# A change to a kernel

A Trainium2 kernel in raw Bass. Each change is traced through the code before it is run; then its result is given, and at the end why.

## The inputs

From the reference program:

~~~python
D_MODEL = 1024
BATCH = 1
SEQ = 512
DEPTH = 2
GRID_W = 64
CTX_LEN = 256
EPS = 1e-6
ROPE_BASE = 10000.0
Q_BLOCK = 128
NEG_INF = -1e30
A_HEADS = 4
A_NOPE = 128
A_ROPE = 64
A_V = 128
A_Q_RANK = 256
A_KV_RANK = 128
B_HEADS = 8
B_KV_HEADS = 2
B_HD = 64
WINDOW = 128
C_HEADS = 4
C_DK = 64
C_DV = 128
C_DECAY_RANK = 16
C_DECAY_TEMP = 16.0
C_CHUNK = 64
D_HEADS = 4
D_KV_HEADS = 2
D_HD = 128
N_BRANCH = 4
BRANCH_W = 512
D_FF = 4 * D_MODEL
A_COLS = A_Q_RANK + A_KV_RANK + A_ROPE
B_COLS = (B_HEADS + 2 * B_KV_HEADS) * B_HD
C_COLS = 2 * C_HEADS * C_DK + 2 * C_HEADS * C_DV + 2 * C_DECAY_RANK
D_COLS = (D_HEADS + 2 * D_KV_HEADS) * D_HD
GATE_COLS = N_BRANCH * D_MODEL
IN_SPLITS = (A_COLS, B_COLS, C_COLS, D_COLS, GATE_COLS)
IN_COLS = A_COLS + B_COLS + C_COLS + D_COLS + GATE_COLS
kernel_name = 'hybrid_parallel_mixer_flow_block'
_drawn_inputs = setup_inputs
def setup_inputs(seed: int = 0) -> dict:
    key = jax.random.key(seed)
    ks = jax.random.split(key, 24)
    f32 = jnp.float32
    L, D = DEPTH, D_MODEL
    def nrm(k, shape, scale):
        return jax.random.normal(k, shape, f32) * scale
    def gain(k, shape):
        return 1.0 + 0.05 * jax.random.normal(k, shape, f32)
    return {
        'x': nrm(ks[0], (BATCH, SEQ, D), 1.0),
        'c': nrm(ks[1], (BATCH, D), 1.0),
        'ctx': nrm(ks[2], (BATCH, CTX_LEN, D), 1.0),
        'c_ctx': nrm(ks[3], (D,), 1.0),
        'ada_w': nrm(ks[4], (L, D, 6 * D), 0.5 * D ** -0.5),
        'ada_b': nrm(ks[5], (L, 6 * D), 0.01),
        'norm1_w': gain(ks[6], (L, D)),
        'norm2_w': gain(ks[7], (L, D)),
        'w_in': nrm(ks[8], (L, D, IN_COLS), D ** -0.5),
        'mla_q_norm_w': gain(ks[9], (L, A_Q_RANK)),
        'mla_w_uq': nrm(ks[10], (L, A_Q_RANK, A_HEADS * (A_NOPE + A_ROPE)), A_Q_RANK ** -0.5),
        'mla_kv_norm_w': gain(ks[11], (L, A_KV_RANK)),
        'mla_w_ukv': nrm(ks[12], (L, A_KV_RANK, A_HEADS * (A_NOPE + A_V)), A_KV_RANK ** -0.5),
        'swa_sink': nrm(ks[13], (L, B_HEADS), 1.0),
        'gla_w_decay': nrm(ks[14], (L, 2, C_DECAY_RANK, C_HEADS * C_DK), C_DECAY_RANK ** -0.5),
        'gla_b_decay': nrm(ks[15], (L, 2, C_HEADS * C_DK), 0.01),
        'gla_norm_w': gain(ks[16], (L, C_DV)),
        'gqa_q_norm_w': gain(ks[17], (L, D_HD)),
        'gqa_k_norm_w': gain(ks[18], (L, D_HD)),
        'w_branch': nrm(ks[19], (L, N_BRANCH, BRANCH_W, D), BRANCH_W ** -0.5),
        'w_o': nrm(ks[20], (L, D, D), D ** -0.5),
        'mlp_w1': nrm(ks[21], (L, D, D_FF), D ** -0.5),
        'mlp_w2': nrm(ks[22], (L, D_FF, D), D_FF ** -0.5),
        'final_norm_w': gain(ks[23], (D,)),
    }
def setup_inputs(seed=0):
    import zlib
    import numpy as np
    out = dict(_drawn_inputs(seed))
    spreads = {}
    factors = {'norm1_w': 3.5,
     'mla_q_norm_w': 8.0,
     'mla_kv_norm_w': 8.0,
     'swa_sink': 64.0,
     'gla_b_decay': 8.0,
     'gla_norm_w': 7.152,
     'gqa_q_norm_w': 8.0,
     'gqa_k_norm_w': 8.0}
    for name, (base, spread) in spreads.items():
        noise = np.random.default_rng([zlib.crc32(name.encode()), seed]).standard_normal(out[name].shape)
        drawn = base * np.exp(spread * noise) if base else spread * noise
        out[name] = __import__('jax').numpy.asarray(drawn.astype(out[name].dtype))
    for name, factor in factors.items():
        out[name] = (out[name] * factor).astype(out[name].dtype)
    return out
~~~

## The kernel

This version passes the check below. Parts that the changes do not touch are left out, as marked.

~~~python
import numpy as np
import concourse.bass as bass
from concourse import mybir
from contextlib import ExitStack, contextmanager
P = 128
D_MODEL, SEQ, CTX, DEPTH, GRID_W = 1024, 512, 256, 2, 64
T = SEQ + CTX
KT = D_MODEL // P
NB, LB = T // P, SEQ // P
EPS, ROPE_BASE, NEG_INF = 1e-6, 10000.0, -1e30
A_HEADS, A_NOPE, A_ROPE, A_V, A_Q_RANK, A_KV_RANK = 4, 128, 64, 128, 256, 128
B_HEADS, B_KV, B_HD, WINDOW = 8, 2, 64, 128
B_GROUP = B_HEADS // B_KV
C_HEADS, C_DK, C_DV, C_RANK, C_TEMP = 4, 64, 128, 16, 16.0
# ... lines 15 to 20 left out
B0 = A0 + A_Q_RANK + A_KV_RANK + A_ROPE
# ... lines 22 to 29 left out
BRANCH_INDEX = {"A": 0, "B": 1, "C": 2, "D": 3}
ADA_TILES = 6 * D_MODEL // P
ADA_FIRST = 2 * KT
ADA_PER_GROUP = ADA_TILES // (D_FF // D_MODEL)
N_GATE = N_BRANCH * KT
MOD_SHIFT1, MOD_SCALE1, MOD_GATE1, MOD_SHIFT2, MOD_SCALE2, MOD_GATE2 = (KT * n for n in range(6))
# ... lines 36 to 42 stand in the diff
N_PROJ = {b: len(PROJ[b]) for b in BRANCHES}
LEVEL_GATES, WHOLE_GATES = 12, (1, 2)
LATER_GATES = ({"C": LEVEL_GATES + 5 * WHOLE_GATES[0], "A": 3, "B": 8, "D": 4},
               {"C": LEVEL_GATES + 5 * WHOLE_GATES[1], "A": 2, "B": 5, "D": 3})
FIRST_GATE = [{b: sum(n_gates[a] for a in BRANCHES[:n]) for n, b in enumerate(BRANCHES)} for n_gates in LATER_GATES]
COL, N_COLS = {}, 0
for _name, _n in (("ada_b", ADA_TILES), ("norm1", KT), ("norm2", KT), ("final", KT), ("a_q", 2), ("a_kv", 1),
                  ("c_norm", 1), ("d_q", 1), ("d_k", 1), ("c_bias", C_HEADS), ("sink", B_HEADS)):
# ... lines 51 to 53 left out
    def __init__(self, sem, unit=1, half=False, credit=0):
        self.sem, self.unit, self.half, self.credit = sem, unit, half, credit
# ... lines 56 to 60 left out
    def next(self, sig, n=1):
        if self.turn is None:
            self.taken[sig] = self.taken.get(sig, 0) + n
            return self.taken[sig] * sig.unit + sig.credit
        self.body[sig] = self.body.get(sig, 0) + n
        first = (self.taken.get(sig, 0) + self.body[sig]) * sig.unit + sig.credit
        return self.turn * (self.per_turn(sig) * sig.unit) + first
# ... lines 68 to 90 left out
    def next(self, slot, sig):
        free = self.last(slot)
        self.declared[sig] = self.declared.get(sig, 0) + 1
        self.held[slot] = (sig.sem, self.declared[sig] + sig.credit)
        return free
    def job_before_last(self, counts, x, sig):
        before = self.declared.get(sig, 0) + sig.credit - 1 + x
# ... lines 98 to 102 left out
def build(nc, w_ada, w8, w_gate, w_merge, xT, cvec, cols_d, small_d, wdec_d, tabs_d, const_d, glamask_d, winmask_d, out):
# ... lines 104 to 106 left out
    with ctx:
        ROW, N_ROWS = T * 4, 53
# ... lines 109 to 112 left out
        def at(name, shape, dt, offset):
            return nc.alloc_sbuf_tensor_at(name, [P] + shape, dt, offset=arena_at + offset)
        def rows(name, first, n, dt=f32):
            return at(name, [n, T], dt, first * ROW)
        R_X, R_H, R_M, R_Y, R_S = 0, KT, 3 * KT, 4 * KT, 5 * KT
        X = rows("X", R_X, KT)
# ... lines 119 to 124 left out
        XS = rows("XS", R_X, KT)
        SS = rows("SS", R_S, N_ROWS - R_S)
# ... lines 127 to 129 left out
        V = rows("V", R_X, 4)
# ... lines 131 to 140 left out
        for k in range(2):
            raw.append(at(f"raw{k}", [KT, P], f32, offset + k * KT * P * 4))
            wh.append(at(f"wh{k}", [KT, P], f32r, offset + (2 + 2 * k) * KT * P * 4))
            wl.append(at(f"wl{k}", [KT, P], f32r, offset + (3 + 2 * k) * KT * P * 4))
        offset += 6 * KT * P * 4
        ada_g_raw = [at(f"ada_g_raw{k}", [KT, P], f32, offset + k * D_MODEL * 4) for k in range(2)]
        offset += 2 * D_MODEL * 4
        mod_g_t = [at(f"mod_g_t{k}", [P], f32, offset + k * P * 4) for k in range(2)]
        offset += 2 * P * 4
        logits_out = at("logits_out", [T], f32, offset)
        offset += T * 4
# ... lines 152 to 158 stand in the diff
            return t
        ident_all, ones = const("ident", [P + 2]), const("ones", [P])
        ident, sel = ident_all[:, 0:P], ident_all[:, P:P + 2]
        cs_wide = const("cs_wide", [KT, 32])
        tab = const("tab", [2 * SEQ + P])
        glamask = const("glamask", [len(LEVELS), P])
        winmask = const("winmask", [2, P])
# ... lines 166 to 168 left out
        cv, cs = const("cv", [KT * 2]), const("cs", [KT * 2])
        epsc = const("epsc", [1])
        negmax, sums, sink_e = const("negmax", [4]), const("sums", [4]), const("sink_e", [4])
# ... lines 172 to 177 stand in the diff
        level_at = [slot[2][:, 0:SEQ], slot[2][:, SEQ:2 * SEQ]]
        level_ctx_at = [slot[3][:, 0:CTX], slot[3][:, CTX:2 * CTX]]
        later = slot[3][:, SEQ:2 * SEQ]
# ... lines 181 to 184 left out
        def sig(name, **kw):
            return Signal(ctx.enter_context(nc.semaphore(name)), **kw)
        raw_full = [sig(f"raw_full{k}", unit=16, half=True) for k in range(2)]
        ada_full = [sig(f"ada_full{k}", unit=16, half=True) for k in range(2)]
# ... lines 189 to 194 stand in the diff
        job_done = sig("job_done")
        logits_copied, logits_saved = sig("logits_copied"), sig("logits_saved", unit=16)
        logits_back = [sig(f"logits_back{k}", unit=16) for k in range(2)]
# ... lines 198 to 210 left out
        copied, r_read, tr_done = sig("copied"), sig("r_read"), sig("tr_done")
        normed, rot_done, rot_read, roped = sig("normed"), sig("rot_done"), sig("rot_read"), sig("roped")
# ... lines 213 to 228 left out
            return ((0, SEQ), (SEQ, T)) if n == T else ((0, SEQ),)
        def sides(n):
            return ((0, SEQ, 0), (SEQ, T, 1)) if n == T else ((0, SEQ, 0),)
# ... lines 232 to 237 stand in the diff
            tiles = []
            nq = queries(layer) // P
            if branch == "B":
                for g in range(B_KV):
                    for n in range(nq):
                        keys = [m for m in (n - 1, n, n + 1) if 0 <= m < LB] if n < LB else []
                        for j in range(B_GROUP):
                            tiles.append(dict(last=j == B_GROUP - 1, first=j == 0, g=g, j=j, n=n, keys=keys + list(range(LB, NB)),
                                              lat=len(keys), col=j * P, width=B_GROUP * P))
# ... lines 247 to 256 left out
            return C_HEADS if branch == "C" else sum(t["last"] for t in attention_tiles(branch, layer))
        def score_span(branch, tile):
            if branch == "B":
                return SEQ - tile["lat"] * P, T
            return (0, T) if len(tile["keys"]) == NB else (SEQ, T)
        def key_units(tile):
            n = len(tile["keys"])
# ... lines 264 to 282 left out
        EARLY = next(n for n, (kind, j) in enumerate(PROJ["C"]) if kind == "v")
        EARLY_COPIES = sum(kind != "r" for kind, _ in PROJ["C"][:EARLY])
        def decay_slot(h):
            return slot[0 if h else 1]
        LAG = 3
        EXP_AND_LN = "natural_log_exp_and_others"
        SCALE = {"A": (A_NOPE + A_ROPE) ** -0.5, "B": B_HD ** -0.5, "D": D_HD ** -0.5}
# ... lines 290 to 299 stand in the diff
        acc, qi, ki, kit = SS[:, 7, :], SS[:, 8, :], SS[:, 9, :], SS[:, 10, :]
        state = at("state", [NB, P], f32, (R_S + 11) * ROW)
        def level_buffer(n):
            return (n + 1) % 2
        QR, KN = XS[:, 3:5, :], [XS[:, 5, :], XS[:, 6, :], XS[:, 7, :], SS[:, 8, :]]
# ... lines 305 to 314 stand in the diff
        def output_parts(branch, tile, dst):
            if branch == "B":
                g, n = tile["g"], tile["n"]
                src = values_at[0:B_HD, 0:tile["width"]].rearrange("p (a o s) -> p o a s", o=2, s=P)
                return [(dst[odd * B_HD:(odd + 1) * B_HD, 2 * g:2 * g + 2, n * P:(n + 1) * P], src[:, odd, :, :]) for odd in range(2)]
            return [(dst[:, tile["h"], tile["q0"]:tile["q0"] + tile["width"]], values_at[:, 0:tile["width"]])]
# ... lines 321 to 328 left out
        def _(sp):
            def tile(src, dst, full, p, size):
                sp.dma_start(dst[p][:, 0:size, :], src).then_inc(full[p].sem, 16)
            for dst, src in ((cv[:, :], cvec), (cols[:, :, :], cols_d), (ident_all[:, :], const_d)):
                sp.dma_start(dst, src).then_inc(consts_in.sem, 16)
# ... lines 334 to 336 left out
            for c in range(FIRST_PIECES):
                for a in range(2):
                    src = w_ada[a * KT + 2 * c:a * KT + 2 * c + 2].rearrange("t p k n -> p t k n")
                    sp.dma_start(ada_first[c][:, 2 * a:2 * a + 2, :, :], src).then_inc(ada_first_full[c].sem, 16)
# ... lines 341 to 400 left out
        def _(pool):
# ... lines 402 to 407 left out
            def tables(b, layer):
                if b == "C":
                    pool.dma_start(tab[64:64 + 2 * C_RANK, 0:C_HEADS * P], wdec_d[layer]).then_inc(tab_in.sem, 16)
                else:
                    pool.dma_start(tab[:, :], tabs_d[1 if b == "D" else 0]).then_inc(tab_in.sem, 16)
                if b == "A":
                    pool.dma_start(w_small[:, :], small_d[layer]).then_inc(small_in.sem, 16)
            for layer in range(DEPTH):
                nq = queries(layer)
                if layer == 0:
                    for dst, src in ((glamask[:, :, :], glamask_d), (winmask[:, :, :], winmask_d)):
                        pool.dma_start(dst, src).then_inc(masks_in.sem, 16)
# ... lines 420 to 424 left out
                for b, after in zip(BRANCHES, BRANCHES[1:] + "M"):
                    if b == "C":
                        pool.wait_ge(copied.sem, w.next(copied, COPIES["C"] + (OTHER_COPIES if layer else 0)))
# ... lines 428 to 447 left out
        def _(pe):
# ... lines 449 to 451 left out
            def mm(dst, lhsT, rhs, start=True, stop=True):
                return pe.matmul(dst, lhsT, rhs, start=start, stop=stop)
# ... lines 454 to 473 left out
            def first_modulation(c):
                pe.wait_ge(*slots.next(2 + c // 2, mod_t_ready))
                pe.wait_ge(ada_first_full[c].sem, w.next(ada_first_full[c], 2))
                dst = slot[2 + c // 2][:, (c % 2) * SEQ:(c % 2 + 1) * SEQ].rearrange("p (a s) -> p a s", s=P)
# ... lines 478 to 481 left out
            def first_columns(c):
                pe.wait_ge(*slots.next(c // 2, mod_read))
                pe.wait_ge(mod_t_ready.sem, w.next(mod_t_ready))
                for t in range(4):
                    at = (c % 2) * SEQ + 2 * t
# ... lines 487 to 518 left out
            def ones_sum(where, src, n, release, first=True, last=True):
                if first:
                    pe.wait_ge(*slots.next(where, release))
                for lo, hi in chunks(n):
                    ins = mm(slot[where][:, lo:hi], ones[:, :], src[:, lo:hi], start=first, stop=last)
# ... lines 524 to 530 left out
            def later_gate(layer, g, part, first_k, end_k):
# ... lines 532 to 545 left out
                dst, lo, hi = (later[:, 0:SEQ], 0, SEQ) if part == 0 else (later[:, 0:CTX], SEQ, T)
# ... lines 547 to 604 left out
            def project(branch, nq):
                plan = PROJ[branch]
                for n in range(len(plan) + 1):
# ... lines 608 to 631 left out
                        ones_sum(beside, SQ["D"][(n - 1) % 2], nq if kind == "q" else T, ln_read).then_inc(sum_done.sem, 1)
                    elif branch == "A":
                        pe.wait_ge(squared.sem, w.next(squared))
                        if kind == "cq":
                            ones_sum(1, SQ["A"][j], nq, ln_read, j == 0, j == 1).then_inc(sum_done.sem, 1)
                        else:
                            ones_sum(3, SQ["A"][0], T, ln_read).then_inc(sum_done.sem, 1)
# ... lines 639 to 641 left out
            def branch_c(layer, nq):
                nc_q = nq // P
                pe.wait_ge(copied.sem, w.next(copied, COPIES["C"] - EARLY_COPIES))
                chain_begins()
                steps = later_steps("C", layer, C_HEADS * (len(LEVELS) + 1))
# ... lines 647 to 660 left out
                for h in range(C_HEADS):
# ... lines 662 to 665 left out
                    transposes("c0", slot[0], ki, NB, kt_copied).then_inc(kt_done.sem, 1)
# ... lines 667 to 707 left out
            def branch_a(nq):
# ... lines 709 to 714 left out
                for n, (kind, h) in enumerate(order):
                    where = 2 * (n % 2)
                    pe.wait_ge(*slots.next(f"c{where}", copied))
# ... lines 718 to 724 left out
                for h in range(A_HEADS):
                    where = 2 * (h % 2)
                    pe.wait_ge(*slots.next(f"c{where}", copied))
# ... lines 728 to 730 left out
                for n in range(NB):
                    where = 2 * (n % 2)
                    pe.wait_ge(*slots.next(f"c{where}", copied))
                    mm(slot[where][:, 0:A_HEADS * A_V], XS[:, 2, n * P:(n + 1) * P],
                       w_ukv[:, A_HEADS:2 * A_HEADS, :]).then_inc(proj_done.sem, 1)
                pe.wait_ge(copied.sem, w.next(copied, COPIES["A"]))
                for j in range(2):
                    chain_rotate(j, QR[:, j, :])
                pe.wait_ge(roped.sem, w.next(roped, 4))
                chain_over(("c0", "c2", ("rotated", 0), ("rotated", 1)))
            def attention(branch, layer):
# ... lines 742 to 746 left out
                for i in range(len(tiles) + LAG + 1):
                    if i < len(tiles):
                        tile = tiles[i]
                        out_s = slot[i % 2]
                        pe.wait_ge(*slots.next(f"c{i % 2}", exp_ready))
                        a, b = score_span(branch, tile)
                        n = tile["n"]
# ... lines 754 to 768 stand in the diff
                                if hi <= a:
                                    continue
                                if branch == "A":
                                    part = slice((h % 2) * A_ROPE, (h % 2 + 1) * A_ROPE)
                                    mm(out_s[:, lo:hi], QY[:, h, qs_], KN[h][:, lo:hi], start=True, stop=False)
                                    last = mm(out_s[:, lo:hi], QR[part, h // 2, qs_], KR[part, lo:hi], start=False, stop=True)
                                else:
                                    last = mm(out_s[:, lo:hi], QY[:, h, qs_], KD[:, h // (D_HEADS // D_KV), lo:hi])
# ... lines 777 to 779 left out
                    if i > LAG and tiles[i - LAG - 1]["last"]:
# ... lines 781 to 784 left out
                        for x, m in enumerate(tile["keys"]):
                            pt = PT[branch][:, x, 0:tile["width"]]
                            flags = dict(start=x == 0, stop=x == len(tile["keys"]) - 1)
# ... lines 788 to 848 left out
            for layer in range(DEPTH):
# ... lines 850 to 855 left out
                for b in BRANCHES:
                    if b in "BD":
                        pe.wait_ge(tab_in.sem, w.next(tab_in))
                    project(b, nq)
                    if b == "C":
# ... lines 861 to 868 stand in the diff
                    if b != "C":
                        attention(b, layer)
                    merge(b, layer, nq, outputs(b, layer))
# ... lines 872 to 876 left out
        def _(act):
# ... lines 878 to 880 left out
            def done(ins):
                ins.then_inc(act_own.sem, 1)
                act.wait_ge(act_own.sem, w.next(act_own))
            def high(n, p):
                act.wait_ge(raw_full[p].sem, w.next(raw_full[p]))
                size = SIZES[jobs[0] // N_JOBS][n]
                act.activation(wh[p][:, 0:size, :], raw[p][:, 0:size, :], ACT.Copy).then_inc(high_done.sem, 1)
# ... lines 888 to 901 left out
            def rsqrt(src, n, dim, rstd, sums_to_take=1):
                act.wait_ge(sum_done.sem, w.next(sum_done, sums_to_take))
                act.activation(rstd[:, 0:n], src[:, 0:n], ACT.Ln, scale=1.0 / dim, bias=epsc[:, 0:1]).then_inc(ln_read.sem, 1)
# ... lines 905 to 909 left out
            def later_out(layer, part):
# ... lines 911 to 917 left out
                dst, src = (logits_out[:, 0:SEQ], later[:, 0:SEQ]) if part == 0 else (logits_out[:, SEQ:T], later[:, 0:CTX])
                act.activation(dst, src, ACT.Copy).then_inc(logits_copied.sem, 1)
# ... lines 920 to 923 left out
            def later_ada_out(bank):
                g = kept[0]
                act.activation(mod_g_t[g % 2][:, :], bank[:, CTX:CTX + P], ACT.Copy).then_inc(ada_g_copied.sem, 1)
                if g > 0:
                    act.activation(mod[:, ADA_FIRST + g - 1, :], bank[:, CTX + P:CTX + P + 2], ACT.Copy).then_inc(column_read.sem, 1)
            def whole_out(layer, i, more):
# ... lines 930 to 933 left out
                act.activation(logits_out[:, 0:SEQ], level_at[i], ACT.Copy).then_inc(logits_copied.sem, 1)
                if layer == 0:
                    act.activation(logits_out[:, SEQ:T], beside[:, 0:CTX], ACT.Copy).then_inc(logits_copied.sem, 1)
# ... lines 937 to 943 left out
            def norm(n, gain, shift_at, first=False):
# ... lines 945 to 951 left out
                for k in range(KT):
# ... lines 953 to 960 left out
                    act.activation(Hh[:, k, 0:n], tmp[:, k % 2, 0:n], ACT.Copy).then_inc(h_high.sem, 1)
# ... lines 962 to 966 left out
            def project(branch, layer, nq):
                plan = PROJ[branch]
                def copy_out(n, kind, j, s):
                    nn = nq if kind in ("r", "q", "cq") else T
                    if kind == "r":
                        act.activation(QY[:, j, 0:nn], s[:, 0:nn], ACT.Sigmoid).then_inc(sil_ready.sem, 1)
                    elif kind == "misc":
                        act.activation(misc, s[:, 0:T], ACT.Copy).then_inc(copied.sem, 1)
                    elif branch == "C" and kind in "qk":
                        dst, scale = (qq, C_DK ** -0.5) if kind == "q" else (kk, 1.0)
                        for half in range(2):
                            for copy in range(2):
                                ins = act.activation(dst[copy * C_DK:(copy + 1) * C_DK, 2 * j + half, 0:nn],
                                                     s[half * C_DK:(half + 1) * C_DK, 0:nn], ACT.Copy, scale=scale)
                        ins.then_inc(copied.sem, 1)
                    elif kind == "v":
                        act.activation(VT[branch][j % 2], s[:, 0:T], ACT.Copy).then_inc(copied.sem, 1)
                    elif branch == "A":
                        if n == 2:
                            act.wait_ge(sum_done.sem, w.next(sum_done))
# ... lines 987 to 996 stand in the diff
                    if n < len(plan):
                        if plan[n][0] == "misc":
                            act.preload_act_table_set(EXP_AND_LN)
                        p = begin_job()
                        copy_out(n, plan[n][0], plan[n][1], slot[2 * p])
                    if branch == "C" and n == EARLY:
# ... lines 1003 to 1008 stand in the diff
                        act.wait_ge(tr_done.sem, w.next(tr_done))
                        dst = VB[:, :, :].rearrange("p a t -> p (a t)") if branch == "B" else V[:, j, :]
                        act.activation(dst, slot[beside][:, 0:T], ACT.Copy).then_inc(copied.sem, 1)
                    elif branch == "D":
# ... lines 1013 to 1018 stand in the diff
                if branch == "D":
                    act.wait_ge(normed.sem, w.next(normed, 2))
            def branch_c(layer, nq):
                f, b = slice(0, C_DK), slice(C_DK, P)
                hooks = len(LEVELS) + 1
                ends = later_ends("C", layer, C_HEADS * hooks)
# ... lines 1025 to 1033 left out
                def output_high(h):
                    act.wait_ge(y_full.sem, w.next(y_full))
                    act.activation(Yh[:, h, 0:nq], QY[:, h, 0:nq], ACT.Copy).then_inc(y_high.sem, 1)
# ... lines 1037 to 1040 left out
                for h in range(C_HEADS):
# ... lines 1042 to 1055 left out
                    for n, m in enumerate(LEVELS):
# ... lines 1057 to 1067 left out
                        if n == 0:
                            act.wait_ge(kt_done.sem, w.next(kt_done))
                            act.activation(kit, slot[0][:, 0:T], ACT.Copy).then_inc(kt_copied.sem, 1)
                        if n == 1:
                            act.wait_ge(lvl_done.sem, w.next(lvl_done))
                            ins = act.activation(acc[:, 0:SEQ], level_at[0], ACT.Copy)
                            if nq == T:
                                ins = act.activation(acc[:, SEQ:T], level_ctx_at[0], ACT.Copy)
                            ins.then_inc(acc_first.sem, 1)
# ... lines 1077 to 1086 left out
            def branch_a(nq):
                order = [("n", h) for h in range(A_HEADS)] + [("rope", j) for j in range(2)]
                for n, (kind, h) in enumerate(order):
                    act.wait_ge(proj_done.sem, w.next(proj_done))
                    act.activation(QY[:, h, 0:nq] if kind == "n" else QR[:, h, 0:nq], slot[2 * (n % 2)][:, 0:nq], ACT.Copy).then_inc(copied.sem, 1)
                act.wait_ge(normed.sem, w.next(normed, 3))
                for h in range(A_HEADS):
                    act.wait_ge(proj_done.sem, w.next(proj_done))
                    act.activation(KN[h], slot[2 * (h % 2)][:, 0:T], ACT.Copy).then_inc(copied.sem, 1)
                va = VA[:, :, :].rearrange("p a t -> p (a t)")
                for n in range(NB):
                    act.wait_ge(proj_done.sem, w.next(proj_done))
                    act.activation(va[:, n * SEQ:(n + 1) * SEQ], slot[2 * (n % 2)][:, 0:SEQ], ACT.Copy).then_inc(copied.sem, 1)
            def attention(branch, layer):
# ... lines 1101 to 1104 left out
                for i in range(len(tiles) + LAG + 2):
                    if i - 1 > LAG and tiles[i - LAG - 2]["last"]:
                        act.wait_ge(o_done.sem, w.next(o_done))
                        for hi_, ps in output_parts(branch, tiles[i - LAG - 2], Yh):
                            ins = act.activation(hi_, ps, ACT.Copy)
                        ins.then_inc(y_high.sem, 1)
                    if LAG < i <= len(tiles) + LAG:
                        tile = tiles[i - LAG - 1]
                        for lo, hi in key_units(tile):
                            act.wait_ge(prob_t.sem, w.next(prob_t))
                            act.activation(PT[branch][:, lo:hi, tile["col"]:tile["col"] + P],
                                           unit_bank(units)[:, 0:(hi - lo) * P].rearrange("p (b s) -> p b s", s=P), ACT.Copy).then_inc(pt_ready.sem, 1)
# ... lines 1117 to 1215 left out
        def _(dve):
# ... lines 1217 to 1257 left out
            def low_part(k, n):
                dve.wait_ge(h_high.sem, w.next(h_high))
                dve.tensor_tensor(Hl[:, k, 0:n], tmp[:, k % 2, 0:n], Hh[:, k, 0:n].bitcast(f32), ALU.subtract).then_inc(h_ready.sem, 1)
# ... lines 1261 to 1277 left out
            def first_norm(layer):
# ... lines 1279 to 1281 left out
                for c in range(FIRST_PIECES):
                    dve.wait_ge(ada_read.sem, w.next(ada_read, 4))
                    src = slot[2 + c // 2][:, (c % 2) * SEQ:(c % 2 + 1) * SEQ]
                    dve.tensor_copy(mod_t[:, c * SEQ:(c + 1) * SEQ], src).then_inc(mod_t_ready.sem, 1)
# ... lines 1286 to 1304 left out
            def rope(row, rotated_at, t, parts=P, src=None):
                src = row if src is None else src
# ... lines 1307 to 1311 left out
                dve.tensor_tensor(row[r, 0:SEQ], row[r, 0:SEQ], t[r, 0:SEQ], ALU.add).then_inc(roped.sem, 1)
            def decay_sums(layer, h):
# ... lines 1314 to 1321 left out
                for c in range(NB):
                    ins = dve.tensor_tensor_scan(cx[:, c, 1:P], ones[:, 0:P - 1], lc[:, c, 0:P - 1], 0.0, ALU.mult, ALU.add)
# ... lines 1324 to 1328 left out
                dve.tensor_tensor(diff[0].rearrange("p (b s) -> p b s", s=P), totb, cumy.rearrange("p (b s) -> p b s", s=P),
                                  ALU.subtract).then_inc(diff_ready.sem, 1)
            def project(branch, layer, nq):
                plan = PROJ[branch]
                for n in range(len(plan) + 1):
# ... lines 1334 to 1341 left out
                    if n > 0 and branch == "D" and plan[n - 1][0] in "qk":
                        kind, j = plan[n - 1]
                        nn = nq if kind == "q" else T
                        row = QY[:, j, 0:nn] if kind == "q" else KD[:, j, 0:nn]
                        dve.wait_ge(rstd_ready.sem, w.next(rstd_ready))
                        dve.scalar_tensor_tensor(out=row, in0=row, scalar=col(layer, "d_" + kind), in1=RSTD["D"][(n - 1) % 2][:, 0:nn],
                                                 op0=ALU.mult, op1=ALU.mult).then_inc(normed.sem, 1)
                    back = 2 if branch == "D" else 1
# ... lines 1350 to 1355 stand in the diff
                dve.wait_ge(r_read.sem, w.next(r_read, 4))
                hooks = len(LEVELS) + 1
                ends = later_ends("C", layer, C_HEADS * hooks)
# ... lines 1359 to 1378 left out
                def output_low(h):
                    dve.wait_ge(y_full.sem, w.next(y_full))
                    dve.wait_ge(y_high.sem, w.next(y_high))
                    dve.tensor_tensor(Yl[:, h, 0:nq], QY[:, h, 0:nq], Yh[:, h, 0:nq].bitcast(f32), ALU.subtract).then_inc(y_low.sem, 1)
                for h in range(C_HEADS):
                    if h > 0:
                        decay_sums(layer, h)
                    def difference(n):
# ... lines 1387 to 1389 left out
                        dve.tensor_tensor(diff[level_buffer(n)][:, 0:nq].rearrange("p (b s) -> p b s", s=2 * m),
                                          cumy[:, 0:nq].rearrange("p (b s) -> p b s", s=2 * m), mid, ALU.subtract).then_inc(diff_ready.sem, 1)
                    def overlay(n):
# ... lines 1393 to 1399 left out
                        ins = dve.copy_predicated(acc[:, 0:SEQ].rearrange("p (b s) -> p b s", s=P), mask.to_broadcast([P, LB, P]),
                                                  level_at[n % 2].rearrange("p (b s) -> p b s", s=P))
                        if nq == T:
                            ins = dve.copy_predicated(acc[:, SEQ:T].rearrange("p (b s) -> p b s", s=P), mask.to_broadcast([P, NB - LB, P]),
                                                      level_ctx_at[n % 2].rearrange("p (b s) -> p b s", s=P))
                        ins.then_inc(lvl_read.sem, 1)
# ... lines 1406 to 1419 left out
                    def state_step(step):
                        for part, order in orders:
                            src, dst = order[step], order[step + 1]
                            if step == 0:
                                ins = dve.tensor_copy(state[part, dst, :], ds[part, src, :])
                            else:
                                ins = dve.scalar_tensor_tensor(out=state[part, dst, :], in0=state[part, src, :], scalar=dec[part, src:src + 1],
# ... lines 1427 to 1485 left out
            def attention(branch, layer):
# ... lines 1487 to 1489 left out
                for i in range(len(tiles) + LAG + 2):
# ... lines 1491 to 1493 left out
                    if i < len(tiles):
# ... lines 1495 to 1499 left out
                        if branch == "B":
                            head = tile["g"] * B_GROUP + tile["j"]
                            ins = dve.tensor_scalar(negmax[:, s:s + 1], rowmax[:, s:s + 1], -SCALE[branch], nsink[:, head:head + 1], ALU.mult, ALU.min)
                        else:
                            ins = dve.tensor_scalar(negmax[:, s:s + 1], rowmax[:, s:s + 1], -SCALE[branch], None, ALU.mult)
# ... lines 1505 to 1517 left out
                    if i - 1 > LAG and tiles[i - LAG - 2]["last"]:
                        dve.wait_ge(y_high.sem, w.next(y_high))
                        for (lo_, ps), (hi_, _) in zip(output_parts(branch, tiles[i - LAG - 2], Yl), output_parts(branch, tiles[i - LAG - 2], Yh)):
                            ins = dve.tensor_tensor(lo_, ps, hi_.bitcast(f32), ALU.subtract)
# ... lines 1522 to 1590 left out
            def add_to_x(k, where, gate_at, n):
                for lo, hi, side in sides(n):
                    ins = dve.scalar_tensor_tensor(out=X[:, k, lo:hi], in0=slot[where][:, lo:hi], scalar=mod[:, gate_at + k, side:side + 1],
# ... lines 1594 to 1606 left out
            for layer in range(DEPTH):
# ... lines 1608 to 1620 left out
                if layer == 0:
                    dve.wait_ge(masks_in.sem, w.next(masks_in, 2))
# ... lines 1623 to 1635 left out
                for k in range(KT):
                    dve.wait_ge(m_high.sem, w.next(m_high))
                    dve.tensor_tensor(Ml[:, k, 0:nq], M[:, k, 0:nq], Mh[:, k, 0:nq].bitcast(f32), ALU.subtract).then_inc(m_low.sem, 1)
# ... lines 1639 to 1649 left out
def tiles_of(w, cols):
    k = w.shape[0]
    return np.ascontiguousarray(w[:, cols].reshape(k // P, P, len(cols) // P, P).transpose(2, 1, 0, 3))
# ... lines 1653 to 1667 left out
def kernel(x, c, ctx, c_ctx, ada_w, ada_b, norm1_w, norm2_w, w_in, mla_q_norm_w, mla_w_uq, mla_kv_norm_w, mla_w_ukv,
# ... lines 1669 to 1678 left out
    span = lambda start, n: np.arange(start, start + n)
    ada, w8, w_gate, w_merge, cols, small, wdec = [], [], [], [], [], [], []
    for l in range(DEPTH):
        ada.append(tiles_of(ada_w[l], span(0, 6 * D_MODEL)))
        zero = np.zeros((D_MODEL, P - A_ROPE - 2 * C_RANK), np.float32)
        misc = np.concatenate([w_in[l][:, span(A0 + A_Q_RANK + A_KV_RANK, A_ROPE)], w_in[l][:, span(C_LR, 2 * C_RANK)], zero], 1)
        w8 += [tiles_of(w_in[l], span(C_R, 512)), tiles_of(misc, span(0, P)), tiles_of(w_in[l], span(C_Q, 256)),
# ... lines 1686 to 1693 stand in the diff
            w8.append(tiles_of(mlp_w1[l], span(g * D_MODEL, D_MODEL)))
            w8.append(tiles_of(mlp_w2[l][g * D_MODEL:(g + 1) * D_MODEL], span(0, D_MODEL)))
        for b in BRANCHES:
            i = BRANCH_INDEX[b]
            w_gate.append(tiles_of(w_in[l], span(G0 + i * D_MODEL, D_MODEL)))
            w_merge.append(tiles_of(w_branch[l, i], span(0, D_MODEL)))
        per = lambda a: a.reshape(-1, P).T
        decay_bias = np.stack([np.concatenate([gla_b_decay[l, d, h * C_DK:(h + 1) * C_DK] for d in range(2)]) for h in range(C_HEADS)], 1)
        cols.append(np.concatenate([per(ada_b[l]), per(norm1_w[l]), per(norm2_w[l]), per(final_norm_w), per(mla_q_norm_w[l]),
# ... lines 1703 to 1733 left out
~~~

## The check

Each version is built for the chip and then run in the instruction-level simulator with its race detector on. The run must end, and the outputs must be finite and agree with the reference within bounds. A version can fail by a data race, a semaphore race, a deadlock, NaN or inf, wrong values, a read of memory that it has not written, or a refusal by the build. The simulator fills memory that was never written with NaN and refuses most reads of bytes that still belong to an earlier tile.

## Change 1, to the kernel above

~~~diff
--- before.py
+++ after.py
@@ -36,7 +36,7 @@
 PROJ = {
     "C": [("r", h) for h in range(4)] + [("misc", 0), ("q", 0), ("q", 1), ("k", 0), ("k", 1)] + [("v", h) for h in range(4)],
     "A": [("cq", 0), ("cq", 1), ("ckv", 0)],
-    "B": [("q", j) for j in range(4)] + [("k", 0), ("v", 0)],
+    "B": [("k", 0)] + [("q", j) for j in range(4)] + [("v", 0)],
     "D": [("q", j) for j in range(4)] + [("k", 0), ("k", 1), ("v", 0), ("v", 1)],
 }
 FIRST_PIECES = KT // 2
@@ -152,7 +152,9 @@
         ada_raw = ada_g_raw
         logits_in = [SS[:, 8 + k, :] for k in range(2)]
         cursor = [offset]
+        const_at = {}
         def const(name, shape):
+            const_at[name] = cursor[0]
             t = at(name, shape, f32, cursor[0])
             cursor[0] += (4 * int(np.prod(shape)) + 31) // 32 * 32
             assert cursor[0] <= arena_bytes
@@ -172,6 +174,8 @@
         rowmax, recip = const("rowmax", [4]), const("recip", [4])
         tot, dec = const("tot", [NB]), const("dec", [NB])
         nsink = const("nsink", [B_HEADS])
+        tab_offset = const_at["tab"]
+        ident_r, winmask_r = at("ident_r", [P], f32r, tab_offset), at("winmask_r", [2, P], f32r, tab_offset + P * 4)
         cos_t, sin_t, rot_t = tab[:, 0:SEQ], tab[:, SEQ:2 * SEQ], tab[:, 2 * SEQ:2 * SEQ + P]
         slot = [ctx.enter_context(nc.psum_tensor(f"slot{k}", [P, 1024], f32)) for k in range(4)]
         unit_at, values_at = [slot[2][:, 0:SEQ], slot[2][:, SEQ:2 * SEQ]], slot[3][:, 0:SEQ]
@@ -189,6 +193,7 @@
         ada_first_full = [sig(f"ada_first_full{c}", unit=16) for c in range(FIRST_PIECES)]
         x_first = [sig(f"x_first{k}", unit=16) for k in range(2)]
         masks_in = sig("masks_in", unit=16)
+        split_high, split_low, masks_split = sig("split_high"), sig("split_low"), sig("masks_split")
         ada_g_full = [sig(f"ada_g_full{k}", unit=16) for k in range(2)]
         ada_read = sig("ada_read")
         high_done, low_done = sig("high_done"), sig("low_done")
@@ -232,6 +237,7 @@
         def col(layer, name, k=0):
             return cols[:, layer, COL[name] + k:COL[name] + k + 1]
         COPIES = {b: sum({"r": 0, "v": 2}.get(kind, 1) for kind, _ in PROJ[b]) for b in BRANCHES}
+        B_SPLITS = sum(kind != "v" for kind, _ in PROJ["B"])
         COPIES["A"] += A_HEADS + A_HEADS // 2 + A_HEADS + NB
         OTHER_COPIES = sum(COPIES[b] for b in BRANCHES[1:])
         def attention_tiles(branch, layer):
@@ -290,10 +296,13 @@
         PB = {"A": [XS[:, k, :] for k in range(3)] + [SS[:, 9, :]], "B": [SS[:, 3 + k, :] for k in range(4)], "D": [SS[:, 3 + k, :] for k in range(4)]}
         PT = {"A": at("PT_A", [NB, SEQ], f32, (R_S + 4) * ROW), "B": at("PT_B", [NB, SEQ], f32, (R_S + 7) * ROW)}
         PT["D"] = PT["B"]
-        QB, KB = XS[:, 1:5, :], XS[:, 0, :]
+        QS = rows("QS", R_X, B_HEADS, f32r)
+        KS = [rows(f"KS{k}", R_S + k, 1, f32r) for k in range(3)] + [rows("KS3", R_S + 12, 1, f32r)]
+        K_HIGH, K_LOW = [KS[0][:, 0, :], KS[1][:, 0, :]], [KS[2][:, 0, :], KS[3][:, 0, :]]
+        QT = [SS[:, 3 + k, :] for k in range(3)]
         KD = at("KD", [2, T], f32, (R_X + 4) * ROW)
-        VT = {"C": [XS[:, 4, :], XS[:, 5, :]], "B": [XS[:, 6, :], XS[:, 6, :]], "D": [XS[:, 6, :], XS[:, 7, :]]}
-        VB = at("VB", [NB, P], f32, (R_X + 5) * ROW)
+        VT = {"C": [XS[:, 4, :], XS[:, 5, :]], "B": [SS[:, 6, :], SS[:, 6, :]], "D": [XS[:, 6, :], XS[:, 7, :]]}
+        VB = at("VB", [NB, P], f32, (R_S + 11) * ROW)
         la, cumx, cumy = SS[:, 0, :], SS[:, 1, :], SS[:, 2, :]
         diff, ee = [SS[:, 3, :], XS[:, 4, :]], [SS[:, 4, :], XS[:, 5, :]]
         ks, qs = [SS[:, 5, :], XS[:, 6, :]], [SS[:, 6, :], XS[:, 7, :]]
@@ -305,10 +314,10 @@
         KR = SS[:, 11, :]
         SQ = {"A": [SS[:, 9, :], SS[:, 10, :]], "D": [SS[:, 0, :], SS[:, 1, :]]}
         RSTD = {"A": [XS[:, 5, :], XS[:, 6, :]], "D": [SS[:, 2, :], SS[:, 3, :]]}
-        ROT = {"A": SS[:, 10, :], "B": SS[:, 11, :], "D": SS[:, 11, :]}
+        ROT = {"A": SS[:, 10, :], "B": SS[:, 7, :], "D": SS[:, 11, :]}
         def rotated(branch, kind, j):
             if branch == "B":
-                return QB[:, j, :] if kind == "q" else KB
+                return QT[(1 + j if kind == "q" else 0) % 3]
             return QY[:, j, :] if kind == "q" else KD[:, j, :]
         def flat1(ap):
             return ap.rearrange("p (a t) -> p a t", a=1)
@@ -754,15 +763,18 @@
                         qs_ = slice(n * P, (n + 1) * P)
                         if branch == "B":
                             g, j = tile["g"], tile["j"]
-                            part = slice(g * B_HD, (g + 1) * B_HD)
-                            q = QB[part, j, qs_]
-                            for x, m in enumerate(tile["keys"][:tile["lat"]]):
-                                dst = out_s[:, a + x * P:a + (x + 1) * P]
-                                edge = m != n
-                                mm(dst, q, KB[part, m * P:(m + 1) * P], start=True, stop=not edge)
-                                if edge:
-                                    mm(dst, ident[:, :], winmask[:, 0 if m < n else 1, :], start=False, stop=True)
-                            last = mm(out_s[:, SEQ:T], q, KB[part, SEQ:T])
+                            q = QS[:, 2 * j + g, qs_]
+                            near = tile["keys"][:tile["lat"]]
+                            edges = [m for m in near if m != n]
+                            if near:
+                                keys = slice(near[0] * P, (near[-1] + 1) * P)
+                                mm(out_s[:, a:SEQ], q, K_HIGH[g][:, keys], start=True, stop=False)
+                                mm(out_s[:, a:SEQ], q, K_LOW[g][:, keys], start=False, stop=False)
+                            for m in edges:
+                                dst = out_s[:, a + (m - near[0]) * P:a + (m - near[0] + 1) * P]
+                                mm(dst, ident_r[:, :], winmask_r[:, 0 if m < n else 1, :], start=False, stop=m == edges[-1])
+                            mm(out_s[:, SEQ:T], q, K_HIGH[g][:, SEQ:T], start=True, stop=False)
+                            last = mm(out_s[:, SEQ:T], q, K_LOW[g][:, SEQ:T], start=False, stop=True)
                         else:
                             h = tile["h"]
                             for lo, hi in ((0, SEQ), (SEQ, T)):
@@ -861,8 +873,9 @@
                         branch_c(layer, nq)
                     if b == "A":
                         branch_a(nq)
-                    if b == "B" and layer == 0:
-                        pe.wait_ge(masks_in.sem, w.next(masks_in, 2))
+                    if b == "B":
+                        pe.wait_ge(split_low.sem, w.next(split_low, B_SPLITS))
+                        pe.wait_ge(masks_split.sem, w.next(masks_split))
                     if b in "BD":
                         pe.wait_ge(copied.sem, w.next(copied, COPIES[b]))
                         pe.wait_ge(roped.sem, w.next(roped, sum(kind != "v" for kind, _ in PROJ[b])))
@@ -987,10 +1000,25 @@
                         act.activation(SQ["A"][n % 2][:, 0:nn], s[:, 0:nn], ACT.Square).then_inc(squared.sem, 1)
                         act.activation(XS[:, n, 0:nn], s[:, 0:nn], ACT.Copy).then_inc(copied.sem, 1)
                     elif branch == "B":
-                        act.activation(QB[:, j, 0:nn] if kind == "q" else KB[:, 0:nn], s[:, 0:nn], ACT.Copy).then_inc(copied.sem, 1)
+                        if n >= 3:
+                            act.wait_ge(split_low.sem, w.next(split_low))
+                        act.activation(rotated("B", kind, j)[:, 0:nn], s[:, 0:nn], ACT.Copy).then_inc(copied.sem, 1)
                     else:
                         act.activation(SQ["D"][n % 2][:, 0:nn], s[:, 0:nn], ACT.Square).then_inc(squared.sem, 1)
                         act.activation(QY[:, j, 0:nn] if kind == "q" else KD[:, j, 0:nn], s[:, 0:nn], ACT.Copy).then_inc(copied.sem, 1)
+                def split_into_high(kind, j):
+                    act.wait_ge(roped.sem, w.next(roped))
+                    src = rotated("B", kind, j)
+                    for g in range(B_KV):
+                        part = slice(g * B_HD, (g + 1) * B_HD)
+                        if kind == "q":
+                            ins = act.activation(QS[part, 2 * j + g, 0:nq], src[part, 0:nq], ACT.Copy)
+                        else:
+                            for copy in range(2):
+                                ins = act.activation(K_HIGH[g][copy * B_HD:(copy + 1) * B_HD, 0:T], src[part, 0:T], ACT.Copy)
+                    ins.then_inc(split_high.sem, 1)
+                if branch == "B":
+                    act.wait_ge(roped.sem, w.next(roped, 4 + (6 if layer else 0)))
                 if branch == "C":
                     act.preload_act_table(ACT.Sigmoid)
                 for n in range(len(plan) + 1):
@@ -1003,6 +1031,8 @@
                         decays(layer, 0)
                     if n == 0:
                         continue
+                    if branch == "B" and n >= 2 and plan[n - 2][0] in "qk":
+                        split_into_high(*plan[n - 2])
                     kind, j = plan[n - 1]
                     beside = 1 + 2 * ((n - 1) % 2)
                     if kind == "v":
@@ -1013,6 +1043,12 @@
                         if n > 2:
                             act.wait_ge(normed.sem, w.next(normed))
                         rsqrt(slot[beside], nq if kind == "q" else T, D_HD, RSTD["D"][(n - 1) % 2])
+                if branch == "B":
+                    if layer == 0:
+                        act.wait_ge(masks_in.sem, w.next(masks_in, 2))
+                    act.activation(ident_r[:, :], ident, ACT.Copy)
+                    act.activation(winmask_r[:, :, :], winmask[:, :, :], ACT.Copy).then_inc(masks_split.sem, 1)
+                    act.wait_ge(split_low.sem, w.next(split_low, B_SPLITS - 2))
                 if branch == "A":
                     rsqrt(slot[1], nq, A_Q_RANK, RSTD["A"][0], 1)
                     rsqrt(slot[3], T, A_KV_RANK, RSTD["A"][1], 1)
@@ -1350,6 +1386,21 @@
                     if branch in "BD" and n >= back and plan[n - back][0] in "qk":
                         rope(rotated(branch, *plan[n - back]), slot[1 + 2 * ((n - back) % 2)], ROT[branch])
                         dve.wait_ge(roped.sem, w.next(roped))
+                    if branch == "B" and n >= 2 and plan[n - 2][0] in "qk":
+                        split_into_low(nq, *plan[n - 2])
+            def split_into_low(nq, kind, j):
+                dve.wait_ge(split_high.sem, w.next(split_high))
+                src = rotated("B", kind, j)
+                for g in range(B_KV):
+                    part, other = slice(g * B_HD, (g + 1) * B_HD), slice((1 - g) * B_HD, (2 - g) * B_HD)
+                    if kind == "q":
+                        high = QS[part, 2 * j + g, 0:nq].bitcast(f32)
+                        ins = dve.tensor_tensor(QS[other, 2 * j + g, 0:nq], src[part, 0:nq], high, ALU.subtract)
+                    else:
+                        high = K_HIGH[g][part, 0:T].bitcast(f32)
+                        for copy in range(2):
+                            ins = dve.tensor_tensor(K_LOW[g][copy * B_HD:(copy + 1) * B_HD, 0:T], src[part, 0:T], high, ALU.subtract)
+                ins.then_inc(split_low.sem, 1)
             def branch_c(layer, nq):
                 f, b = slice(0, C_DK), slice(C_DK, P)
                 dve.wait_ge(copied.sem, w.next(copied, COPIES["C"] + (OTHER_COPIES if layer else 0)))
@@ -1686,8 +1737,9 @@
                tiles_of(w_in[l], span(C_K, 256)), tiles_of(w_in[l], span(C_V, 512))]
         w8.append(tiles_of(w_in[l], span(A0, A_Q_RANK + A_KV_RANK)))
         heads = [g * B_GROUP + j for j in range(B_GROUP) for g in range(B_KV)]
+        w8.append(tiles_of(w_in[l], span(B0 + B_HEADS * B_HD, B_KV * B_HD)))
         w8.append(tiles_of(w_in[l], np.concatenate([span(B0 + h * B_HD, B_HD) for h in heads])))
-        w8.append(tiles_of(w_in[l], span(B0 + B_HEADS * B_HD, 2 * B_KV * B_HD)))
+        w8.append(tiles_of(w_in[l], span(B0 + (B_HEADS + B_KV) * B_HD, B_KV * B_HD)))
         w8.append(tiles_of(w_in[l], span(D0, (D_HEADS + 2 * D_KV) * D_HD)))
         w8.append(tiles_of(w_o[l], span(0, D_MODEL)))
         for g in range(FF_GROUPS):
~~~

### Trace

1. Hunks in order.
- PROJ["B"] becomes k, q0..q3, v.
- `const_at` records byte offsets. `ident_r` and `winmask_r` (f32r) are laid over the start of `tab`.
- Three semaphores are added: `split_high`, `split_low`, `masks_split`. `B_SPLITS` counts five.
- `QS` takes XS rows 0-7 and `KS` takes SS rows 0, 1, 2, 12. `QT` takes SS 3-5, `VT["B"]` SS 6, `VB` row 11, ROT["B"] SS 7.
- PE scores use f32r operands: one wide high pass, one wide low pass, and mask adds at the edges.
- PE waits on `split_low` and `masks_split` instead of `masks_in`.
- ACT gains guarded copies, `split_into_high`, a `roped` skip and mask copies. DVE gains `split_into_low`.
- The host reorders the B weight tiles.

2. Host order against PROJ. The first tile is `span(B0 + 512, 128)`, the two kv heads for k. Next come 512 permuted columns, four q tiles with head g*4+j on partitions g*64. Last is `span(B0 + 640, 128)` for v. That makes 1+4+1 = 6 tiles, matching k, q0..q3, v.

3. Layout. One row is 768*4 = 3072 bytes, and S holds rows 0..12 since 53-40 = 13. KS3 at row 12 is inside. `PT["B"]` is 6*512*4 = 12288 bytes, rows 7-10. `VB` is 6*128*4 = 3072 bytes, row 11. During attention the live sets are QS in X 0-7, KS in S 0-2 and 12, PB in S 3-6, PT in 7-10, and VB in 11. These are disjoint.

4. Which projection scratch is later overwritten? QT (3-5) and VT (6) become PB, and ROT (7) becomes PT. ACT ends project with `split_low` for B_SPLITS-2 = 3, on top of two waits in the loop, so all five DVE split reads precede its attention work. VT is read by the PE transposes, whose `tr_done` ACT waits on. ROT is last read by the final rope, whose `roped` ACT also took.

5. QT rotation. k goes to QT[0], q0 to 1, q1 to 2, q2 to (1+2)%3 = 0, q3 to 1. At n=3 ACT waits for `split_low` 1 (k) before writing QT[0]. At n=4 it waits for 2 (q0) before QT[1]. n=5 is v, which takes an earlier branch and does not wait. The PE rotation read of k precedes `roped` for k, which precedes its split.

6. Split counts. The ACT loop runs n=0..6, and `n >= 2 and plan[n - 2][0] in "qk"` holds for n=2..6, plan[0..4], giving five `split_high`. DVE has the same condition: five `split_low`. PE waits for five. Per layer all three consumers advance by five.

7. ACT on `roped`. At layer 0 it skips 4, which matches PE's `w.next(roped, 4)` in branch_a, then takes 1 per split, reaching 9. Then D adds four q and two k, 6, and layer 1's A adds 4: the skip is 10, matching `4 + (6 if layer else 0)`. This assumes A before B before D, as the LATER_GATES order suggests; the BRANCHES line is left out.

8. Can the new waits form a cycle? DVE at n=1 ropes k. At n=2 it ropes q0, then waits for `split_high` of k. ACT at n=2 copies q1, then waits for `roped` of k, already given at DVE n=1. ACT n=3 waits for `split_low` of k, behind the rope of q0, which needs the PE rotation of q0 and so ACT's copy at n=1. A middle trip, n=4: ACT needs `split_low` of q0, given at DVE n=3 after `split_high` of q0 at ACT n=3. At n=6 ACT splits q3, roped at DVE n=5. Each edge points to an earlier trip or an earlier place in the same trip. DVE's lines 1334-1341 and begin_job are left out; DVE's rope at n sits at the same place among them as before.

9. Algebra. QS head 2j+g carries high on part g and `src - high` on the other part, so both halves are written for 0:nq. K_HIGH[g] carries the same high on both halves, and K_LOW[g] the same residue on both. A 128-deep contraction gives (qh+ql)·kh, and the second pass gives (qh+ql)·kl. That is the full product over 64 dimensions. Layer 1 reads only n < 4, inside nq=512; keys are written to T.

10. Operand rules. The Trainium skill's VectorE page warns about two SBUF inputs in different quadrants. `src[part]` and `high` both start at g*64, so they share one; only the output moves to the other half. Outputs are f32r rounded by ACT or DVE, as `Hh` and `Hl` are, and each score matmul has f32r on both sides. No stale half is read.

11. PSUM flags. n=1: near = 0,1,2, a = 512-384 = 128, start over 128:512, low accumulates, then masks at 128:256 and 384:512. n=0: near 0,1, a=256, mask for m=1 at 384:512. n=3: near 2,3, mask for m=2 at 256:384. Each near list has an edge, so a stop is always issued. Does the stop on a partial span matter? The PSUM page of the Trainium skill says last_mm behaves as 0x0. Context keys use the slot's second bank with their own start. For n=4,5 near is empty and only that bank is written; `score_span` then gives 512..768.

12. Mask copies. ident_r covers tab bytes 0-511 and winmask_r 512-1535, inside cos (0-2047). ACT writes them after taking the fifth B `roped`, so no B rope still reads cos. `rot_t`, at byte 4096, is untouched. winmask arrival is covered by `masks_in` 2 at layer 0, and PE waits for `masks_split` after the winmask copy. The ident copy precedes it on ACT's strict FIFO, so it too is covered. -1e30 stays finite.

13. Is the D table DMA into `tab[:, :]` held until PE has finished B scores? If the pool queue released it on the end of B's ropes, it would overwrite ident_r during attention. The waits before that call are in left-out lines 428-447. Nothing printed shows the pool waiting on a rope signal. This stays open and is the main risk.

14. Earlier owners of newly used rows. A's KN (XS 5-7, SS 8), QR (XS 3-4), PT_A (SS 4-7) and KR (row 11) are read by PE in A's attention. B's copies follow PE's B jobs, which PE issues after A. QS and KS writes follow `roped` of B, later still. Afterwards D's KD, VT and SQ writes follow D jobs, behind PE's B reads. Which earlier buffers lie on row 12 is not printed.

15. Copied counts. COPIES["B"] = 5+2 = 7; ACT gives five copies plus VT and VB. The splits use their own semaphore, so slot release numbers stay.

16. Weighing. No certain fault appears in printed lines. The riskiest new access is PE's read of `ident_r`/`winmask_r` in table space: its write side is closed by `pe.wait_ge(masks_split.sem, ...)`, while its release towards the D table lies in unseen pool lines. The QT reuse closes with `if n >= 3: act.wait_ge(split_low...)`. The forecast is a pass, with a data race on `tab` as the alternative.

Verdict before the run: it passes the check (chance of passing: 66 in 100).

### Result

The version passed the check. It also gave the right result on a Trainium2 chip.

## Why change 1 passed

A near version failed with a data race:

~~~text
RaceCondition: Single-core race (core 0)
READ(SS_61) without proper synchronization with prior op WRITE(SS_61) which is DVE instruction #514, but this READ is only synchronized with DVE instructions through #511.
Prior Instruction I-21651 : DVE TensorTensor wait:S[rot_read]>=4 out=[dt.float32@SS_61_set+2304:[[9984, 128], [1, 512]]] in=[dt.float32@SS_61_set+2304:[[9984, 128], [1, 512]], dt.float32@SS_61_set+5376:[[9984, 128], [1, 512]]] op=AluOpType.add  update:S[roped]++1
Current Instruction I-17625 : ACT Activation wait:S[roped]>=1 out=[dt.float32r@KS0_111_set:[[768, 64], [1, 768]]] in=[dt.float32@SS_61_set+2304:[[9984, 64], [1, 768]], 0, 1, 0] func=ActivationFunctionType.Copy 
~~~

From that version to this one:

~~~diff
--- before.py
+++ after.py
@@ -1018,4 +1018,6 @@
                                 ins = act.activation(K_HIGH[g][copy * B_HD:(copy + 1) * B_HD, 0:T], src[part, 0:T], ACT.Copy)
                     ins.then_inc(split_high.sem, 1)
+                if branch == "B":
+                    act.wait_ge(roped.sem, w.next(roped, 4 + (6 if layer else 0)))
                 if branch == "C":
                     act.preload_act_table(ACT.Sigmoid)
~~~

The place most easily broken is the cumulative count on `roped`. DVE raises it in A's ropes too, but before this change ACT never waited on it. The new `split_into_high` calls `act.wait_ge(roped.sem, w.next(roped))`, and `w.next` counts only what ACT itself has taken. Without a skip, the first such wait asks for 1, which A's ropes have already met.

The near version shows this. Its message has ACT reading SS row 3 (`SS_61_set+2304`, which is 3*768, so `QT[0]`) into KS0 under `wait:S[roped]>=1`, while the prior write is DVE's rope add of k into the same bytes. ACT is synchronized only through DVE #511, and the write is #514.

The line `act.wait_ge(roped.sem, w.next(roped, 4 + (6 if layer else 0)))` takes A's four increments first, so k's split waits for 5. At layer 1 it takes D's six from layer 0 and A's four again. PE's own `w.next(roped, 4)` and `sum(kind != "v" ...)` give the same totals: 4 for A, 5 for B, 6 for D. The rule is in the code: a wait on a running count must include every increment made since that engine last counted, up to the one it waits for.

The trace in hindsight. The forecast was right. Step 7 decided it: skip 4 at layer 0, reach 9, then 6 + 4 = 10, which is the line the near version lacks. Step 13 rested on left-out pool lines; the passing run with the race detector shows the D table load into `tab` is ordered after PE's reads in the simulator, and the chip gave the right result. Step 8 rested on left-out DVE and `begin_job` lines, and the run ended without deadlock. Steps 7 and 14 also leaned on an unprinted branch order and unprinted users of row 12; the run raised nothing there.

To carry over. When an engine begins to wait on a semaphore that other phases also raise, add up every increment made before its first wait and between its later groups, per layer, and check that the engine's own count includes them.
